# A change to a kernel

A Trainium2 kernel in Tile for eight cores. Each change is traced through the code before it is run; then its result is given, and at the end why.

## The inputs

From the reference program:

~~~python
D_MODEL = 2048
BATCH = 1
SEQ = 256
DEPTH = 2
GRID_W = 64
N_MIXERS = 2
HEAD_DIM = 128
A_HEADS = 16
A_KV_HEADS = 4
ROPE_THETA = 10000.0
A_Q_BLOCK = 128
A_QKV_WIDTH = (A_HEADS + 2 * A_KV_HEADS) * HEAD_DIM
B_GROUPS = ((128, 1), (512, 4), (2048, 16))
B_HEADS_PER_GROUP = 8
B_Q_BLOCK = 64
B_WIDTH = len(B_GROUPS) * B_HEADS_PER_GROUP * HEAD_DIM
B_QKV_WIDTH = 3 * B_WIDTH
REL_BUCKETS = 32
REL_MAX_DISTANCE = 1024
D_FF = 5632
CONV_WIDTH = 3
EPS = 1e-6
NEG_INF = -1e30
N_A_LAYERS = (DEPTH + 1) // 2
N_B_LAYERS = DEPTH // 2
kernel_name = "hybrid_axial_gqa_dilated_convffn_encoder"
_drawn_inputs = setup_float32
def setup_float32(seed: int = 0) -> dict:
    key = jax.random.key(0)
    ks = jax.random.split(key, 16)
    f32 = jnp.float32
    nrm = lambda k, shape, sc: jax.random.normal(k, shape, f32) * sc
    return {
        "x": jax.random.normal(ks[0], (BATCH, SEQ, D_MODEL), f32),
        "a_w_qkv": nrm(ks[1], (N_A_LAYERS, D_MODEL, A_QKV_WIDTH), D_MODEL ** -0.5),
        "a_w_o": nrm(ks[2], (N_A_LAYERS, A_HEADS * HEAD_DIM, D_MODEL), (A_HEADS * HEAD_DIM) ** -0.5),
        "a_q_gain": 1.0 + nrm(ks[3], (N_A_LAYERS, HEAD_DIM), 0.02),
        "a_k_gain": 1.0 + nrm(ks[4], (N_A_LAYERS, HEAD_DIM), 0.02),
        "b_w_qkv": nrm(ks[5], (N_B_LAYERS, D_MODEL, B_QKV_WIDTH), D_MODEL ** -0.5),
        "b_w_o": nrm(ks[6], (N_B_LAYERS, B_WIDTH, D_MODEL), B_WIDTH ** -0.5),
        "rel_bias": nrm(ks[7], (REL_BUCKETS, len(B_GROUPS) * B_HEADS_PER_GROUP), 0.5),
        "mix_norm": 1.0 + nrm(ks[8], (DEPTH, D_MODEL), 0.02),
        "ffn_norm": 1.0 + nrm(ks[9], (DEPTH, D_MODEL), 0.02),
        "w_up": nrm(ks[10], (DEPTH, D_MODEL, 2 * D_FF), D_MODEL ** -0.5),
        "conv_w": nrm(ks[11], (DEPTH, CONV_WIDTH, 2 * D_FF), CONV_WIDTH ** -0.5),
        "conv_b": nrm(ks[12], (DEPTH, 2 * D_FF), 0.01),
        "w_down": nrm(ks[13], (DEPTH, D_FF, D_MODEL), D_FF ** -0.5),
        "final_norm": 1.0 + nrm(ks[14], (D_MODEL,), 0.02),
    }
def setup_float32(seed=0):
    import zlib
    import numpy as np
    out = dict(_drawn_inputs(seed))
    spreads = {}
    factors = {'a_q_gain': 8.0,
     'a_k_gain': 8.0,
     'mix_norm': 8.0,
     'conv_b': 5.507,
     'final_norm': 21.625,
     'ffn_norm': 4.929,
     'rel_bias': 3.565}
    for name, (base, spread) in spreads.items():
        noise = np.random.default_rng([zlib.crc32(name.encode()), seed]).standard_normal(out[name].shape)
        drawn = base * np.exp(spread * noise) if base else spread * noise
        out[name] = __import__('jax').numpy.asarray(drawn.astype(out[name].dtype))
    for name, factor in factors.items():
        out[name] = (out[name] * factor).astype(out[name].dtype)
    return out
def setup_inputs():
    return {k: jnp.asarray(v).astype(jnp.bfloat16) for k, v in setup_float32(0).items()}
~~~

## The kernel

This version passes the check below.

~~~python
import math
import ml_dtypes
import numpy as np
import concourse.bass as bass
from concourse import mybir
BF = mybir.dt.bfloat16
F32 = mybir.dt.float32
F16 = mybir.dt.float16
I32 = mybir.dt.int32
ALU = mybir.AluOpType
ACTF = mybir.ActivationFunctionType
AX = mybir.AxisListType
G8 = [list(range(8))]
ALL = ("core_a", "core_b", "hbm")
EPS = 1e-6
SCALE = 128 ** -0.5
NEG = -1e30
FF = 704
def input_shard_spec():
    return {
        "a_w_o": (None, None, ALL),
        "b_w_o": (None, None, ALL),
        "w_down": (None, ALL, None),
        "ffn_norm": (None, ALL),
        "final_norm": (ALL,),
    }
def _bf(a):
    return np.ascontiguousarray(np.asarray(a, np.float32).astype(ml_dtypes.bfloat16))
def _bucket(rel):
    nb, max_exact = 16, 8
    base = np.where(rel > 0, nb, 0)
    n = np.abs(rel)
    nf = np.maximum(n, 1).astype(np.float32)
    large = max_exact + (
        np.log(nf / np.float32(max_exact)) / np.float32(math.log(1024 / max_exact)) * np.float32(nb - max_exact)
    ).astype(np.int32)
    large = np.minimum(large, nb - 1)
    return base + np.where(n < max_exact, n, large)
def _rope_tables():
    pos = np.arange(256)
    inv = (10000.0 ** (-np.arange(32, dtype=np.float64) / 32)).astype(np.float32)
    rows = (pos // 64).astype(np.float32)[:, None] * inv[None]
    cols = (pos % 64).astype(np.float32)[:, None] * inv[None]
    t = [np.cos(rows), np.cos(cols), np.sin(rows), np.sin(cols), -np.sin(rows), -np.sin(cols)]
    return np.stack(t, axis=1).astype(np.float32)
def kernel(tc, ins, outs):
    nc = tc.nc
    out = outs[0]
    ident_np = np.eye(128)
    c_ident = nc.inline_tensor(_bf(np.stack([ident_np, ident_np[::-1]], axis=1)), name="c_ident")
    c_rope = nc.inline_tensor(np.ascontiguousarray(_rope_tables().reshape(2, 128, 6, 32).transpose(1, 0, 2, 3)), name="c_rope")
    delta = np.arange(511) - 255
    oh = np.zeros((32, 512), np.float32)
    oh[_bucket(delta), np.arange(511)] = 1.0
    c_oh = nc.inline_tensor(_bf(oh), name="c_oh")
    mk = np.full((24, 512), NEG, np.float32)
    for g, dil in enumerate((1, 4, 16)):
        ok = (np.abs(delta) <= 64 * dil) & (delta % dil == 0)
        mk[g * 8:(g + 1) * 8, :511][:, ok] = 0.0
    c_mask = nc.inline_tensor(mk, name="c_mask")
    with tc.sbuf_pool(name="const", bufs=1) as cp, tc.sbuf_pool(name="wts", bufs=1) as wp, \
            tc.sbuf_pool(name="big", bufs=1) as bp, tc.sbuf_pool(name="work", bufs=2) as kp, \
            tc.psum_pool(name="ps", bufs=7) as pp, tc.psum_pool(name="pw", bufs=1) as pw, \
            tc.tile_pool(name="dr", bufs=1, space=bass.MemoryType.DRAM) as dp:
        def bank(shape=(128, 512), dt=F32, name="bk"):
            return pp.tile(list(shape), dt, name=name, tag="bk")
        chain = []
        def after(inst, on, why):
            tc.add_manual_dep(inst.ins, on.ins.name, mybir.DependencyInfo(mybir.DependencyClass.Sync, mybir.DependencyReason.DATA), reason=why)
        def load(out_, in_, depth=3):
            d = nc.sync.dma_start(out=out_, in_=in_)
            if len(chain) >= depth:
                after(d, chain[-depth], "pace")
            chain.append(d)
            return d
        gates = {}
        def opens(name, inst):
            for d in gates.pop(name, []):
                after(d, inst, name)
        ordered = tc.manual_schedule(engines={mybir.EngineType.PE, mybir.EngineType.DVE, mybir.EngineType.Activation, mybir.EngineType.SP})
        ordered.__enter__()
        x_sb = [bp.tile([128, 2048], BF, name=f"x_sb{t}", tag=("A", "A2")[t]) for t in range(2)]
        ident = cp.tile([128, 2, 128], BF, name="ident")
        idb = ident[:, 0, :]
        flip = ident[:, 1, :]
        grow0 = cp.tile([16, 128], BF, name="grow0")
        grow = cp.tile([8, 128], BF, name="grow")
        rope = bp.tile([128, 2, 6, 32], F32, name="rope", tag="oy0")
        gqk = cp.tile([128, 2, 128], BF, name="gqk")
        nc.sync.dma_start(out=x_sb[0][:], in_=ins["x"][0, 0:128, :])
        pid = nc.sync.partition_id()
        nc.scalar.dma_start(out=ident[:], in_=c_ident[:, :, :])
        nc.scalar.dma_start(out=grow0[:], in_=ins["mix_norm"][0, :].rearrange("(k p) -> k p", p=128))
        identf = cp.tile([128, 128], F32, name="identf")
        wqa = wp.tile([128, 16, 512], BF, name="wqa", tag="wqa")
        aq = ins["a_w_qkv"]
        kv = pid // 2
        chunks = ((0, 4), (4, 8), (8, 12), (12, 14), (14, 16))
        for c, (k0, k1) in enumerate(chunks):
            rows = slice(k0 * 128, k1 * 128)
            ks = slice(k0, k1)
            nc.sync.dma_start(out=wqa[:, ks, 0:256], in_=aq[0, rows, bass.ds(pid * 256, 256)].rearrange("(k p) c -> p k c", p=128))
            nc.sync.dma_start(out=wqa[:, ks, 256:384], in_=aq[0, rows, bass.ds(kv * 128 + 2048, 128)].rearrange("(k p) c -> p k c", p=128))
            nc.sync.dma_start(out=wqa[:, ks, 384:512], in_=aq[0, rows, bass.ds(kv * 128 + 2560, 128)].rearrange("(k p) c -> p k c", p=128))
            if c == 0:
                nc.sync.dma_start(out=x_sb[1][:], in_=ins["x"][0, 128:256, :])
            if c == 2:
                nc.sync.dma_start(out=gqk[:, 0, :], in_=ins["a_q_gain"][0, :].partition_broadcast(128))
                nc.sync.dma_start(out=gqk[:, 1, :], in_=ins["a_k_gain"][0, :].partition_broadcast(128))
                nc.sync.dma_start(out=rope[:], in_=c_rope[:, :, :, :])
        def small(out_, in_):
            nc.sync.dma_start(out=out_, in_=in_)
        xres = cp.tile([128, 2, 256], BF, name="xres")
        small(xres[:], ins["x"][0, :, bass.ds(pid * 256, 256)].rearrange("(t p) c -> p t c", p=128))
        small(grow[0:4, :], ins["ffn_norm"][:, :].rearrange("l (k p) -> (l k) p", p=128))
        small(grow[4:6, :], ins["mix_norm"][1, bass.ds(pid * 256, 256)].rearrange("(k p) -> k p", p=128))
        gfin = cp.tile([128, 256], BF, name="gfin")
        onesw = bp.tile([128, 512], BF, name="onesw", tag="warm")
        nc.vector.memset(onesw[:], 1.0)
        onesf = cp.tile([128, 128], F32, name="onesf")
        nc.vector.memset(onesf[:], 1.0)
        oneb = cp.tile([128, 1], BF, name="oneb")
        nc.vector.memset(oneb[:], 1.0)
        nhalf = cp.tile([128, 4], F32, name="nhalf")
        nc.vector.memset(nhalf[:], -0.5)
        dummy = cp.tile([128, 1], F32, name="dummy")
        def warm(n, cols=512):
            a = onesw[:, 0:128]
            wbank = pw.tile([128, 512], F32, name="wbank", tag="pw")
            for _ in range(n):
                nc.tensor.matmul(wbank[:, 0:cols], a, onesw[:, 0:cols], start=True, stop=True)
        def preload(func):
            nc.scalar.activation(dummy[:], nhalf[:, 0:1], func)
        idh = cp.tile([128, 128], F16, name="idh")
        nc.vector.tensor_copy(idh[:], idb)
        nc.gpsimd.tensor_copy(identf[:], idb)
        ssx = cp.tile([128, 2], F32, name="ssx")
        junk = bp.tile([128, 2048], BF, name="junk", tag="hx0")
        xT = [bp.tile([128, 16, 128], BF, name=f"xT{t}", tag=("B", "B2")[t]) for t in range(2)]
        wqs = wqa[:].bitcast(F16)
        gTa = cp.tile([128, 16], F32, name="gTa")
        pq = [bank(), bank()]
        def x_in(t):
            nc.scalar.activation(junk[:], x_sb[t][:], ACTF.Square, accum_out=ssx[:, t:t + 1])
            for gk in range(2):
                pt = bank([128, 8, 128], BF)
                for k in range(8):
                    kb = gk * 8 + k
                    nc.tensor.transpose(pt[:, k, :], x_sb[t][:, kb * 128:(kb + 1) * 128], idb)
                nc.vector.tensor_copy(xT[t][:, gk * 8:(gk + 1) * 8, :], pt[:])
        def qkv_mm(c, t):
            for kb in range(*chunks[c]):
                nc.tensor.matmul(pq[t][:], xT[t][:, kb, :], wqs[:, kb, :], start=kb == 0, stop=kb == 15)
        def fold(c):
            for kb in range(*chunks[c]):
                nc.vector.tensor_scalar(wqs[:, kb, :], wqa[:, kb, :], gTa[:, kb:kb + 1], None, ALU.mult)
        preload(ACTF.Exp)
        warm(8)
        x_in(0)
        pg = bank([128, 16], BF)
        nc.tensor.transpose(pg[:], grow0[:], idb[0:16, 0:16])
        nc.vector.tensor_copy(gTa[:], pg[:])
        fold(0)
        warm(5)
        qkv_mm(0, 0)
        x_in(1)
        qkv_mm(0, 1)
        tab = [bp.tile([128, 2, 3, 128], F32, name=f"tab{t}", tag=("act", "qkT")[t]) for t in range(2)]
        def tables(t):
            for hh, gi in ((0, 0), (2, 1)):
                g4 = gqk[:, gi, :].rearrange("p (a b c) -> p a b c", a=2, b=2)
                cv_ = tab[t][:, 0, hh, :].rearrange("p (a b c) -> p a b c", a=2, b=2)
                sv_ = tab[t][:, 1, hh, :].rearrange("p (a b c) -> p a b c", a=2, b=2)
                nc.gpsimd.tensor_tensor(cv_, rope[:, t, 0:2, :].unsqueeze(2).to_broadcast([128, 2, 2, 32]), g4, ALU.mult)
                nc.gpsimd.tensor_tensor(sv_, rope[:, t, 2:6, :].rearrange("p (b a) c -> p a b c", b=2), g4, ALU.mult)
            nc.scalar.copy(tab[t][:, :, 1, :], tab[t][:, :, 0, :])
        rstd = cp.tile([128, 2], F32, name="rstd")
        fold(1)
        for t in range(2):
            qkv_mm(1, t)
        epsv = cp.tile([128, 2], F32, name="epsv")
        nc.vector.tensor_scalar(rstd[:], ssx[:], 1.0 / 2048, EPS, ALU.mult, ALU.add)
        nc.vector.tensor_scalar(epsv[:], rstd[:], EPS, None, ALU.mult)
        nc.gpsimd.tensor_tensor(rstd[:], rstd[:], nhalf[:, 0:2], ALU.pow)
        fold(2)
        qkv_mm(2, 0)
        fold(3)
        qkv_mm(3, 0)
        qkv_mm(2, 1)
        fold(4)
        for t in range(2):
            tables(t)
        qkv_mm(4, 0)
        qkv_mm(3, 1)
        qkv_mm(4, 1)
        stok = cp.tile([128, 2], F32, name="stok")
        sinv = cp.tile([128, 2], F32, name="sinv")
        sbc = cp.tile([128, 256], F32, name="sbc")
        nc.vector.tensor_scalar(stok[:].bitcast(I32), rstd[:].bitcast(I32), 0x7F800000, None, ALU.bitwise_and)
        nc.vector.reciprocal(sinv[:], stok[:])
        dg0 = [kp.tile([128, 128], F32, name="dg") for _ in range(2)]
        for t in range(2):
            nc.vector.tensor_scalar(dg0[t][:], identf[:], stok[:, t:t + 1], None, ALU.mult)
        woa = [bp.tile([128, 8, 256], BF, name=f"woa{i}", tag=("A", "A2")[i]) for i in range(2)]
        crow = cp.tile([88, 128], BF, name="crow")
        cw = ins["conv_w"].rearrange("l t n -> (l t) n")
        cb = ins["conv_b"]
        aux = bp.tile([32, 2048], BF, name="aux", tag="B")
        oh_sb = aux[:, 0:512]
        ln = aux[0:24, 512:1024]
        mask_sb = aux[0:24, 1024:2048].bitcast(F32)
        rb = cp.tile([32, 24], BF, name="rb")
        smalls = []
        for gv in range(2):
            for lt in range(6):
                smalls.append((crow[gv * 30 + lt * 5:gv * 30 + lt * 5 + 5, :], cw[lt, bass.ds(pid * FF + gv * 5632, 640)].rearrange("(c p) -> c p", p=128)))
            smalls.append((crow[60:66, gv * 64:(gv + 1) * 64], cw[:, bass.ds(pid * FF + gv * 5632 + 640, 64)]))
            for l in range(2):
                smalls.append((crow[66 + gv * 10 + l * 5:71 + gv * 10 + l * 5, :], cb[l, bass.ds(pid * FF + gv * 5632, 640)].rearrange("(c p) -> c p", p=128)))
            smalls.append((crow[86:88, gv * 64:(gv + 1) * 64], cb[:, bass.ds(pid * FF + gv * 5632 + 640, 64)]))
        smalls += [(oh_sb, c_oh[:, :]), (mask_sb, c_mask[:, :]), (rb[:], ins["rel_bias"][:, :]), (gfin[:], ins["final_norm"][:].partition_broadcast(128))]
        def some_small(n):
            for _ in range(min(n, len(smalls))):
                small(*smalls.pop(0))
        def load_up(l):
            w = wp.tile([128, 16, 2 * FF], BF, name=f"wup{l}", tag="wup")
            w5 = wp.tile([128, 16, 128], BF, name=f"w5{l}", tag="w5")
            for r in range(8):
                for gv in range(2):
                    d = load(w[:, r * 2:(r + 1) * 2, gv * FF:(gv + 1) * FF],
                         ins["w_up"][l, r * 256:(r + 1) * 256, bass.ds(pid * FF + gv * 5632, FF)].rearrange("(k p) c -> p k c", p=128))
                    n = 2 * r + gv
                    if n >= (8, 8)[l]:
                        gates.setdefault(f"up{l}", []).append(d)
                    elif n >= 4:
                        gates.setdefault(("o0", "y0")[l], []).append(d)
                    some_small(2)
            return w, w5
        def load_down(l):
            w = wp.tile([128, 6, 2048], BF, name=f"wdn{l}", tag="wdn")
            for c in range(5):
                for h in range(2):
                    load(w[:, c, h * 1024:(h + 1) * 1024], ins["w_down"][l, c * 128:(c + 1) * 128, h * 1024:(h + 1) * 1024])
            load(w[0:64, 5, :], ins["w_down"][l, 640:704, :])
            return w
        for i in range(2):
            for h in range(2):
                load(woa[i][:, h * 4:h * 4 + 4], ins["a_w_o"][0, i * 1024 + h * 512:i * 1024 + h * 512 + 512].rearrange("(k p) c -> p k c", p=128))
                some_small(2)
        wup0 = load_up(0)
        some_small(99)
        qT = bp.tile([128, 3, 256], F32, name="qTa", tag="qTa")
        va = cp.tile([128, 2, 128], F16, name="va")
        cs = cp.tile([128, 2, 3], F32, name="cs")
        scq = cp.tile([128, 2, 2], F32, name="scq")
        nscq = cp.tile([128, 2, 2], F32, name="nscq")
        rq = [kp.tile([128, 3, 128], F32, name="t1", tag="wa") for _ in range(2)]
        rt = [kp.tile([128, 3, 128], F32, name="t2", tag="wb") for _ in range(2)]
        ptq = [bank([128, 2, 128], F32) for _ in range(2)]
        ptk = bank([128, 2, 128], F32)
        def head_ssq(t, heads):
            for hh in heads:
                nc.scalar.activation(junk[:, hh * 128:(hh + 1) * 128], pq[t][:, hh * 128:(hh + 1) * 128], ACTF.Square, accum_out=cs[:, t, hh:hh + 1])
        def rope_mul(t, h0, h1):
            n = h1 - h0
            qk = pq[t][:, h0 * 128:h1 * 128]
            nc.vector.tensor_tensor(rq[t][:, h0:h1], qk.rearrange("p (h d) -> p h d", h=n), tab[t][:, 0, h0:h1], ALU.mult)
            t2v = rt[t][:, h0:h1].rearrange("p h (a b c) -> p (h a) b c", a=2, b=2)
            qv = qk.rearrange("p (x b c) -> p x b c", x=2 * n, b=2)
            sgv = tab[t][:, 1, h0:h1].rearrange("p h (a b c) -> p (h a) b c", a=2, b=2)
            for b in range(2):
                nc.vector.tensor_tensor(t2v[:, :, b, :], qv[:, :, 1 - b, :], sgv[:, :, 1 - b, :], ALU.mult)
        def rope_add(t, h0, h1):
            nc.vector.tensor_tensor(rq[t][:, h0:h1], rq[t][:, h0:h1], rt[t][:, h0:h1], ALU.add)
        def head_rstd(h0, h1):
            c = cs[:, :, h0:h1]
            nc.vector.scalar_tensor_tensor(c, c, 1.0 / 128, epsv[:].unsqueeze(2).to_broadcast([128, 2, h1 - h0]), ALU.mult, ALU.add)
            nc.gpsimd.tensor_tensor(c, c, nhalf[:].rearrange("p (t h) -> p t h", t=2)[:, :, 0:h1 - h0], ALU.pow)
        def k_out(t):
            kk = kp.tile([128, 128], F32, name="kk", tag="dg")
            nc.vector.tensor_scalar(kk[:], rq[t][:, 2, :], cs[:, t, 2:3], None, ALU.mult)
            nc.tensor.transpose(ptk[:, t, :], kk[:], identf[:])
        def q_out(t):
            for hh in range(2):
                nc.tensor.transpose(ptq[t][:, hh, :], rq[t][:, hh, :], identf[:])
        def q_copy(t):
            cp_ = nc.scalar.copy if t == 0 else nc.vector.tensor_copy
            cp_(qT[:, 0:2, t * 128:(t + 1) * 128], ptq[t][:, 0:2])
        hres = cp.tile([128, 2, 256], F32, name="hres")
        gT = cp.tile([128, 8], F32, name="gT")
        prx = bank([128, 520], BF)
        prv = prx[:, 0:512].rearrange("p (j t f) -> p j t f", j=2, t=2)
        for t in range(2):
            for j in range(2):
                nc.tensor.transpose(prv[:, j, t, :], xres[:, t, j * 128:(j + 1) * 128], idb)
        nc.tensor.transpose(prx[:, 512:518], grow[0:6, :], idb[0:6, 0:6])
        pb0 = bank([128, 256], F32)
        for t in range(2):
            nc.tensor.matmul(pb0[:, t * 128:(t + 1) * 128], onesf[:], dg0[t][:], start=True, stop=True)
        def v_copy(t):
            nc.scalar.activation(va[:, t, :], pq[t][:, 384:512], ACTF.Copy, scale=rstd[:, t:t + 1])
        head_ssq(0, (2,))
        rope_mul(0, 0, 3)
        head_ssq(1, (2,))
        head_rstd(2, 3)
        rope_add(0, 0, 3)
        head_ssq(0, (0, 1))
        v_copy(0)
        warm(2)
        q_out(0)
        q_copy(0)
        rope_mul(1, 2, 3)
        rope_add(1, 2, 3)
        head_ssq(1, (0, 1))
        warm(1)
        k_out(0)
        k_out(1)
        nc.scalar.copy(qT[:, 2, :], ptk[:].rearrange("p t q -> p (t q)"))
        head_rstd(0, 2)
        nc.scalar.copy(sbc[:], pb0[:])
        nc.scalar.copy(hres[:], prx[:, 0:512].rearrange("p (j n) -> p j n", j=2))
        nc.scalar.copy(gT[:, 0:6], prx[:, 512:518])
        rope_mul(1, 0, 2)
        v_copy(1)
        rope_add(1, 0, 2)
        nc.vector.tensor_scalar(scq[:], cs[:, :, 0:2], SCALE, None, ALU.mult)
        nc.vector.tensor_scalar(nscq[:], scq[:], -1.0, None, ALU.mult)
        def allgather(dst, src, stream):
            with tc.collective(replica_groups=G8, shared_outs=[dst], sems=1, stream=stream) as cc:
                (recv,) = cc.sems
                inc = cc.remote_dma_broadcast_einops(dst, src, remote_sem=recv, repeat="R p f -> S p R f")
                cc.wait_inc(recv, inc, acquire=[dst])
        def alltoall(dst, src, stream):
            with tc.collective(replica_groups=G8, shared_outs=[dst], sems=1, stream=stream) as cc:
                (recv,) = cc.sems
                inc = cc.remote_dma_broadcast_einops(dst, src, remote_sem=recv, rearrange="R p (S f) -> S p R f")
                cc.wait_inc(recv, inc, acquire=[dst])
        psc = [None, None]
        pA = [kp.tile([128, 2, 256], F16, name="pA", tag="wa") for _ in range(2)]
        mxA = cp.tile([128, 2, 2], F32, name="mxA")
        lsA = cp.tile([128, 2, 2], F32, name="lsA")
        pTA = [kp.tile([128, 2, 2, 128], F16, name="pT", tag="wb") for _ in range(2)]
        def a_max(t, hh):
            m = mxA[:, t, hh:hh + 1]
            nc.vector.tensor_reduce(m, psc[t][hh][:], AX.X, ALU.max)
            nc.vector.tensor_tensor(m, m, nscq[:, t, hh:hh + 1], ALU.mult)
            nc.scalar.activation(pA[t][:, hh, :], psc[t][hh][:], ACTF.Exp, bias=m, scale=scq[:, t, hh:hh + 1], accum_out=lsA[:, t, hh:hh + 1])
        def a_norm(t, hh):
            nc.vector.reciprocal(lsA[:, t, hh:hh + 1], lsA[:, t, hh:hh + 1])
            nc.vector.tensor_scalar(pA[t][:, hh, :], pA[t][:, hh, :], lsA[:, t, hh:hh + 1], None, ALU.mult)
        oall = [None, None]
        def a_tail(t):
            a_tail1(t)
            a_tail2(t)
        def a_tail1(t):
            pt = [bank([128, 2, 128], F16) for _ in range(2)]
            for kb in range(2):
                for hh in range(2):
                    nc.tensor.transpose(pt[kb][:, hh, :], pA[t][:, hh, kb * 128:(kb + 1) * 128], idh[:])
            nc.vector.tensor_copy(pTA[t][:, 0], pt[0][:])
            nc.scalar.copy(pTA[t][:, 1], pt[1][:])
        def a_tail2(t):
            po = bank([128, 256], F32)
            for kb in range(2):
                nc.tensor.matmul(po[:], va[:, kb, :], pTA[t][:, kb].rearrange("p h q -> p (h q)"), start=kb == 0, stop=kb == 1)
            osend = kp.tile([128, 256], F16, name="osend", tag="wc")
            opens(f"o{t}", nc.vector.tensor_copy(osend[:], po[:]))
            orecv = bp.tile([128, 8, 256], F16, name=f"oall{t}", tag=f"oy{t}")
            allgather(orecv[:], osend[:], f"s{t}")
            oall[t] = orecv
        def a_scores(t):
            psc[t] = [bank([128, 256], F32) for _ in range(2)]
            for hh in range(2):
                nc.tensor.matmul(psc[t][hh][:], qT[:, hh, t * 128:(t + 1) * 128], qT[:, 2, :], start=True, stop=True)
        a_scores(0)
        q_out(1)
        warm(3)
        a_max(0, 0)
        a_max(0, 1)
        q_copy(1)
        a_scores(1)
        a_norm(0, 0)
        a_norm(0, 1)
        a_tail1(0)
        a_max(1, 0)
        a_tail2(0)
        a_max(1, 1)
        a_norm(1, 0)
        a_norm(1, 1)
        warm(10)
        hx = []
        def wo_a(t, between=None):
            wo_stage(lambda kb: woa[kb // 8][:, kb % 8], oall[t], 2, t, lambda r, m: 2 * r + m, 0, f"s{t + 2}", hx, "up0", between)
        def wo_mm(w, xall, nper, t, kb_of, between=None):
            pha = bank([128, 512], F32)
            ph = [pha[:, 0:128], pw.tile([128, 128], F32, name="phb", tag="pw")[:]]
            for j in range(2):
                nc.tensor.matmul(ph[j], identf[:], hres[:, j, t * 128:(t + 1) * 128], start=True, stop=False)
            for j in range(2):
                n = 0
                for r in range(8):
                    for m in range(nper):
                        nc.tensor.matmul(ph[j], w(kb_of(r, m))[:, j * 128:(j + 1) * 128], xall[:, r, m * 128:(m + 1) * 128],
                                         start=False, stop=n == 8 * nper - 1)
                        n += 1
                if j == 0 and between is not None:
                    between()
            return ph, pha[:, 256:257]
        def wo_stage(w, xall, nper, t, kb_of, gain_col, stream, hd, gate, between=None):
            ph, pss = wo_mm(w, xall, nper, t, kb_of, between)
            steps = wo_rest(ph, pss, t, gain_col, stream, hd, gate)
            next(steps)
            if t == 0:
                next(steps)
            else:
                trail.append(steps)
        trail = []
        def send_hx1():
            next(trail.pop())
        def wo_rest(ph, pss, t, gain_col, stream, hd, gate):
            msg = kp.tile([128, 258], F16, name="msg", tag="msgj0")
            sq = kp.tile([128, 2, 128], BF, name="sq", tag="sqj0")
            ts = slice(t * 128, (t + 1) * 128)
            for j in range(2):
                nc.scalar.activation(sq[:, j, :], ph[j], ACTF.Square)
                nc.vector.scalar_tensor_tensor(msg[:, j * 128:(j + 1) * 128], ph[j], gT[:, gain_col + j:gain_col + j + 1], sbc[:, ts], ALU.mult, ALU.mult)
                nc.vector.tensor_copy(hres[:, j, ts], ph[j])
            yield
            for j in range(2):
                mm = nc.tensor.matmul(pss, sq[:, j, :], oneb[:], start=j == 0, stop=j == 1)
            nc.scalar.copy(msg[:, 256:258].bitcast(F32), pss)
            recv = bp.tile([128, 8, 258], F16, name=f"hx{t}", tag=f"hx{t}")
            allgather(recv[:].bitcast(F32), msg[:].bitcast(F32), stream)
            hd.append(recv)
            yield
        def rstd_row(recv_ssq, dst_row, t):
            nc.vector.tensor_reduce(dst_row, recv_ssq, AX.X, ALU.add)
            nc.vector.tensor_scalar(dst_row, dst_row, 1.0 / 2048, EPS, ALU.mult, ALU.add)
            nc.gpsimd.tensor_tensor(dst_row, dst_row, nhalf[:, 0:1], ALU.pow)
            nc.vector.tensor_tensor(dst_row, dst_row, sinv[:, t:t + 1], ALU.mult)
        def rstd_diag(dst_row):
            dg = kp.tile([128, 128], F32, name="dg")
            nc.vector.tensor_scalar(dg[:], identf[:], dst_row, None, ALU.mult)
            return dg
        def rstd_bc(dg, dst_col):
            pb = bank([128, 128], F32)
            nc.tensor.matmul(pb[:], onesf[:], dg[:], start=True, stop=True)
            nc.scalar.copy(dst_col, pb[:])
        def ssq_view(recv, off):
            return recv[:, :, off:off + 2].bitcast(F32).rearrange("p r o -> p (r o)")
        def up_stage(l, hx, w, hooks):
            rrow = kp.tile([128, 2], F32, name="rrow")
            rbc = kp.tile([128, 256], F32, name="rbc")
            pu = [bank([128, 2, 256], F32) for _ in range(6)]
            def lhs(i, gv, kb):
                if i < 5:
                    return w[0][:, kb, gv * FF + i * 128:gv * FF + (i + 1) * 128]
                return w[1][:, kb, :]
            act = bp.tile([128, 6, 256], F16, name=f"act{l}", tag="act")
            for r in range(8):
                for gv in range(2):
                    nc.vector.tensor_copy(w[1][:, 2 * r:2 * r + 2, gv * 64:(gv + 1) * 64], w[0][:, 2 * r:2 * r + 2, gv * FF + 640:gv * FF + 704])
                if r in hooks:
                    hooks[r]()
                if r == 7:
                    rstd_row(ssq_view(hx[1], 256), rrow[:, 1:2], 1)
                    dgs.append(rstd_diag(rrow[:, 1:2]))
                for i in range(6):
                    for gv in range(2 if i < 5 else 1):
                        for j in range(2):
                            mu = nc.tensor.matmul(pu[i][:, gv, 0:128], lhs(i, gv, 2 * r + j), hx[0][:, r, j * 128:(j + 1) * 128],
                                                  start=r == 0 and j == 0 and gv == 0, stop=r == 7 and j == 1, skip_group_check=True)
                            opens(f"up{l}", mu)
                if r == 1:
                    rstd_row(ssq_view(hx[0], 256), rrow[:, 0:1], 0)
                    dgs = [rstd_diag(rrow[:, 0:1])]
            rstd_bc(dgs[0], rbc[:, 0:128])
            order = (5, 0, 1, 2, 3, 4)
            st = {}
            def wcol(i, gv, tap):
                if i < 5:
                    col = gv * 30 + l * 15 + tap * 5 + i if tap < 3 else 66 + gv * 10 + l * 5 + i
                else:
                    col = 60 + l * 3 + tap if tap < 3 else 86 + l
                return cvT[:, col:col + 1]
            def conv1(i):
                for gv in range(2 if i < 5 else 1):
                    us = kp.tile([128, 256], F32, name=f"us{gv}")
                    nc.vector.tensor_tensor(us[:], pu[i][:, gv, :], rbc[:], ALU.mult)
                    c = kp.tile([128, 256], F32, name=f"cv{gv}", bufs=3)
                    bias = wcol(i, gv, 3) if i == 5 else 0.0
                    nc.scalar.activation(c[:], us[:], ACTF.Identity, bias=bias, scale=wcol(i, gv, 1))
                    d = None
                    if i in (0, 1, 2, 3):
                        d = kp.tile([128, 256], F32, name=f"cd{gv}", tag=("wa", "wb")[gv])
                        nc.scalar.activation(d[:], us[:], ACTF.Identity, scale=wcol(i, gv, 2))
                    st[i, gv] = (us, c, d)
            def conv2(i):
                for gv in range(2 if i < 5 else 1):
                    us, c, d = st[i, gv]
                    nc.vector.scalar_tensor_tensor(c[:, 1:256], us[:, 0:255], wcol(i, gv, 0), c[:, 1:256], ALU.mult, ALU.add)
                    if d is not None:
                        nc.gpsimd.tensor_tensor(c[:, 0:255], c[:, 0:255], d[:, 1:256], ALU.add)
                    else:
                        nc.vector.scalar_tensor_tensor(c[:, 0:255], us[:, 1:256], wcol(i, gv, 2), c[:, 0:255], ALU.mult, ALU.add)
            def silu(i):
                c = st[i, 0][1]
                if i < 5:
                    nc.scalar.activation(c[:], c[:], ACTF.Silu, bias=wcol(i, 0, 3))
                else:
                    nc.scalar.activation(c[0:64, :], c[0:64, :], ACTF.Silu)
                    vl = kp.tile([128, 256], F32, name="vl", tag="wc")
                    nc.scalar.copy(vl[0:64, :], c[64:128, :])
                    st[i, 1] = vl
            def glu(i):
                c = st[i, 0][1]
                if i < 5:
                    nc.vector.scalar_tensor_tensor(act[:, i, :], st[i, 1][1][:], wcol(i, 1, 3), c[:], ALU.add, ALU.mult)
                else:
                    nc.vector.tensor_tensor(act[0:64, 5, :], c[0:64, :], st[i, 1][0:64, :], ALU.mult)
            for n, i in enumerate(order):
                for gv in range(2 if i < 5 else 1):
                    for r in range(8):
                        for j in range(2):
                            nc.tensor.matmul(pu[i][:, gv, 128:256], lhs(i, gv, 2 * r + j), hx[1][:, r, j * 128:(j + 1) * 128],
                                             start=False, stop=r == 7 and j == 1, skip_group_check=True)
                    if n == 0 and gv == 0:
                        rstd_bc(dgs[1], rbc[:, 128:256])
                if n > 1:
                    silu(order[n - 2])
                conv1(i)
                if n > 0:
                    conv2(order[n - 1])
                if n > 1:
                    glu(order[n - 2])
            silu(order[4])
            conv2(order[5])
            glu(order[4])
            silu(order[5])
            glu(order[5])
            return act
        def down_mm(j, act, w, pd, cs_):
            for c in cs_:
                for s_ in range(8):
                    np_ = 64 if c == 5 else 128
                    nc.tensor.matmul(pd[s_ // 2][:, s_ % 2, :], w[0:np_, c, s_ * 256 + j * 128:s_ * 256 + (j + 1) * 128], act[0:np_, c, :],
                                     start=c == 5 and s_ % 2 == 0, stop=c == 4, skip_group_check=True)
        def down_send(l, j, pd):
            snd = bp.tile([128, 8, 256], F16, name=f"snd{l}{j}", tag="B" if j == 0 else "B2")
            for s2 in range(4):
                if s2 % 2 == 0:
                    nc.scalar.copy(snd[:, 2 * s2:2 * s2 + 2, :], pd[s2][:])
                else:
                    last = nc.vector.tensor_copy(snd[:, 2 * s2:2 * s2 + 2, :], pd[s2][:])
            opens(f"snd{j}", last)
            rcv = bp.tile([128, 8, 256], F16, name=f"rcv{l}{j}", tag="A" if j == 0 else "A2")
            alltoall(rcv[:], snd[:].rearrange("p s f -> p (s f)"), f"s{j}")
            return rcv
        def down_reduce(j, rcv, gain_col):
            pr = bank([128, 256], F32)
            nc.tensor.matmul(pr[:], identf[:], hres[:, j, :], start=True, stop=False)
            for r in range(8):
                nc.tensor.matmul(pr[:], idh[:], rcv[:, r, :], start=False, stop=r == 7)
            msg = kp.tile([128, 260], F16, name=f"msgj{j}")
            sq = kp.tile([128, 256], BF, name=f"sqj{j}")
            def square():
                nc.scalar.activation(sq[:], pr[:], ACTF.Square)
            if j == 1:
                square()
            mm = nc.vector.scalar_tensor_tensor(msg[:, 0:256], pr[:], gT[:, gain_col + j:gain_col + j + 1], sbc[:], ALU.mult, ALU.mult)
            if j == 0:
                square()
            nc.vector.tensor_copy(hres[:, j, :], pr[:])
            return msg, sq
        def ssq_mm(sqs):
            pss = bank([128, 2], F32)
            for t in range(2):
                for j in range(2):
                    nc.tensor.matmul(pss[:, t:t + 1], sqs[j][:, t * 128:(t + 1) * 128], oneb[:], start=j == 0, stop=j == 1)
            return pss
        wo_a(0)
        a_tail1(1)
        a_tail2(1)
        preload(ACTF.Silu)
        cvT = cp.tile([128, 88], F32, name="cvT")
        lines = dp.tile([24, 512], BF, name="lines")
        def mid0():
            pc = bank([128, 88], BF)
            warm(2)
            nc.tensor.transpose(pc[:], crow[:], idb[0:88, 0:88])
            nc.vector.tensor_copy(cvT[:], pc[:])
            pl = bank([24, 512], F32)
            nc.tensor.matmul(pl[:], rb[:], oh_sb, start=True, stop=True)
            nc.vector.tensor_tensor(ln, pl[:], mask_sb, ALU.add)
        mid0()
        warm(8)
        wdn = load_down(0)
        small(lines[:], ln)
        act = up_stage(0, hx, wup0, {3: lambda: wo_a(1), 4: send_hx1})
        wqb = wp.tile([128, 16, 9, 128], BF, name="wqb", tag="wqb")
        wqv = wqb[:].rearrange("p (r j) n c -> p r j n c", j=2)
        for j in range(2):
            for j9 in ((0, 1, 3, 4, 6, 7, 2, 5, 8) if j == 0 else (1, 4, 7, 0, 3, 6, 2, 5, 8)):
                src = ins["b_w_qkv"][0, :, bass.ds(pid * 128 + j9 * 1024, 128)].rearrange("(r j p) c -> p r j c", j=2, p=128)
                for h in range(2):
                    d = load(wqv[:, h * 4:h * 4 + 4, j, j9, :], src[:, h * 4:h * 4 + 4, j, :], depth=4)
                    if j == 1 and j9 in (0, 3, 6, 2, 5, 8):
                        gates.setdefault("snd1", []).append(d)
        mflip = cp.tile([128, 3, 384], BF, name="mflip")
        for g in range(3):
            base_ap = lines[bass.ds(pid + g * 8, 1), 0:384]
            small(mflip[:, g, :], bass.AP(base_ap.tensor, base_ap.offset, [[1, 128], [1, 384]], dep_tracking_offset=0))
        wob = wp.tile([128, 24, 256], BF, name="wob", tag="wqa")
        for c in range(4):
            d = load(wob[:, c * 6:(c + 1) * 6], ins["b_w_o"][0, c * 768:(c + 1) * 768].rearrange("(k p) c -> p k c", p=128))
            gates.setdefault("qkv1", []).append(d)
        preload(ACTF.Exp)
        wup1 = load_up(1)
        pd = [bank([128, 2, 256], F32) for _ in range(4)]
        down_mm(0, act, wdn, pd, (5, 0, 1, 2, 3, 4))
        rcv0 = down_send(0, 0, pd)
        pd = [bank([128, 2, 256], F32) for _ in range(4)]
        down_mm(1, act, wdn, pd, (5, 0, 1, 2))
        msg0, sq0 = down_reduce(0, rcv0, 4)
        hj = [bp.tile([128, 8, 256], F16, name="hj0", tag="hx0"), bp.tile([128, 8, 260], F16, name="hj1", tag="hx1")]
        allgather(hj[0][:].bitcast(F32), msg0[:, 0:256].bitcast(F32), "s2")
        down_mm(1, act, wdn, pd, (3, 4))
        rcv1 = down_send(0, 1, pd)
        wdn = load_down(1)
        pqk = [bank([128, 2, 256], F32) for _ in range(3)]
        pv = [bank([128, 384], F32) for _ in range(2)]
        def qk_mm(j, g, c, c0=0, c1=256):
            for r in range(8):
                mm = nc.tensor.matmul(pqk[g][:, c, c0:c1], wqb[:, 2 * r + j, 3 * g + c, :], hj[j][:, r, c0:c1],
                                      start=j == 0 and c == 0 and c0 == 0 and r == 0, stop=j == 1 and r == 7, skip_group_check=True)
                if j == 1:
                    opens("qkv1", mm)
        def v_mm(j, t):
            for r in range(8):
                nc.tensor.matmul(pv[t][:].rearrange("p (g d) -> p g d", g=3), hj[j][:, r, t * 128:(t + 1) * 128],
                                 wqb[:, 2 * r + j, :, :].rearrange("p (g c) d -> p g c d", c=3)[:, :, 2, :],
                                 start=j == 0 and r == 0, stop=j == 1 and r == 7)
        warm(4)
        for g in range(2):
            qk_mm(0, g, 0, 0, 128)
            qk_mm(0, g, 1)
        msg1, sq1 = down_reduce(1, rcv1, 4)
        qk_mm(0, 2, 0, 0, 128)
        pss = ssq_mm((sq0, sq1))
        nc.vector.tensor_copy(msg1[:, 256:260].bitcast(F32), pss[:])
        allgather(hj[1][:].bitcast(F32), msg1[:].bitcast(F32), "s3")
        qk_mm(0, 2, 1)
        v_mm(0, 0)
        v_mm(0, 1)
        rrow = kp.tile([128, 2], F32, name="rrow")
        rbc = kp.tile([128, 256], F32, name="rbc")
        sv = hj[1][:, :, 256:260].bitcast(F32)
        dgs = []
        for t in range(2):
            rstd_row(sv[:, :, t], rrow[:, t:t + 1], t)
            dgs.append(rstd_diag(rrow[:, t:t + 1]))
        qkT = bp.tile([128, 3, 2, 256], F16, name="qkT", tag="qkT")
        vb = bp.tile([128, 2, 3, 128], F16, name="vb", tag="qTa")
        rbq = kp.tile([128, 256], F32, name="rbq", tag="cv0", bufs=3)
        def k_scale(g):
            nc.vector.tensor_tensor(qkT[:, g, 1, :], pqk[g][:, 1, :], rbc[:], ALU.mult)
        def q_scale(g, t):
            ts = slice(t * 128, (t + 1) * 128)
            nc.vector.tensor_tensor(qkT[:, g, 0, ts], pqk[g][:, 0, ts], rbq[:, ts], ALU.mult)
        for g in range(3):
            qk_mm(1, g, 1)
        for t in range(2):
            rstd_bc(dgs[t], rbc[:, t * 128:(t + 1) * 128])
        nc.vector.tensor_scalar(rbq[:], rbc[:], SCALE, None, ALU.mult)
        for g in range(3):
            qk_mm(1, g, 0, 0, 128)
            k_scale(g)
            q_scale(g, 0)
        psA = [None, None]
        psB = [None, None]
        pB = [kp.tile([128, 3, 256], F16, name="pB", tag="wa") for _ in range(2)]
        lsB = [None, None]
        def b_scores(t):
            psA[t] = bank([128, 2, 256], F32)
            psB[t] = bank([128, 256], F32)
            for g in range(3):
                dst = psA[t][:, g, :] if g < 2 else psB[t][:]
                nc.tensor.matmul(dst, qkT[:, g, 0, t * 128:(t + 1) * 128], qkT[:, g, 1, :], start=True, stop=False)
                nc.tensor.matmul(dst, flip, mflip[:, g, 128 - 128 * t:384 - 128 * t], start=False, stop=True)
        def b_max(t):
            mx3 = kp.tile([128, 2], F32, name="mx3")
            nc.vector.tensor_reduce(mx3[:, 0:1], psA[t][:], AX.XY, ALU.max)
            nc.vector.tensor_reduce(mx3[:, 1:2], psB[t][:], AX.X, ALU.max)
            mx = kp.tile([128, 1], F32, name="mxB")
            nc.vector.tensor_reduce(mx[:], mx3[:], AX.X, ALU.max)
            nc.vector.tensor_scalar(mx[:], mx[:], -1.0, None, ALU.mult)
            lsB[t] = kp.tile([128, 2], F32, name="lsB")
            nc.scalar.activation(pB[t][:, 0:2, :], psA[t][:], ACTF.Exp, bias=mx[:], accum_out=lsB[t][:, 0:1])
            nc.scalar.activation(pB[t][:, 2, :], psB[t][:], ACTF.Exp, bias=mx[:], accum_out=lsB[t][:, 1:2])
        def b_norm(t):
            l1 = kp.tile([128, 1], F32, name="l1")
            nc.vector.tensor_tensor(l1[:], lsB[t][:, 0:1], lsB[t][:, 1:2], ALU.add)
            nc.vector.reciprocal(l1[:], l1[:])
            nc.vector.tensor_scalar(pB[t][:], pB[t][:], l1[:], None, ALU.mult)
        yall = [None, None]
        pTB = [None, None]
        def b_tail1(t):
            pt = [bank([128, 2, 2, 128], F16), bank([128, 2, 128], F16)]
            pT = kp.tile([128, 3, 2, 128], F16, name="pTB", tag="wb")
            for g in range(3):
                for kb in range(2):
                    dst = pt[0][:, g, kb, :] if g < 2 else pt[1][:, kb, :]
                    nc.tensor.transpose(dst, pB[t][:, g, kb * 128:(kb + 1) * 128], idh[:])
            nc.vector.tensor_copy(pT[:, 0:2], pt[0][:])
            nc.scalar.copy(pT[:, 2], pt[1][:])
            pTB[t] = pT
        def b_tail2(t):
            pT = pTB[t]
            po = bank([128, 3, 128], F32)
            for g in range(3):
                for kb in range(2):
                    nc.tensor.matmul(po[:, g, :], vb[:, kb, g, :], pT[:, g, kb, :], start=kb == 0, stop=kb == 1)
            ysend = kp.tile([128, 384], F16, name="ysend", tag="wc")
            mm = nc.vector.tensor_copy(ysend[:], po[:].rearrange("p g q -> p (g q)"))
            opens(f"y{t}", mm)
            yall[t] = bp.tile([128, 8, 384], F16, name=f"yall{t}", tag=f"oy{t}")
            allgather(yall[t][:], ysend[:], f"s{t}")
        def v_out(t):
            nc.scalar.activation(vb[:, t].rearrange("p g d -> p (g d)"), pv[t][:], ACTF.Copy, scale=rrow[:, t:t + 1])
        warm(2)
        b_scores(0)
        b_max(0)
        for t in range(2):
            v_mm(1, t)
            v_out(t)
        b_norm(0)
        b_tail1(0)
        for g in range(2):
            qk_mm(0, g, 0, 128, 256)
        b_tail2(0)
        qk_mm(0, 2, 0, 128, 256)
        for g in range(3):
            qk_mm(1, g, 0, 128, 256)
            q_scale(g, 1)
        hx = []
        def wo_b(t, between=None):
            wo_stage(lambda kb: wob[:, kb], yall[t], 3, t, lambda r, m: m * 8 + r, 2, f"s{t + 2}", hx, "up1", between)
        b_scores(1)
        b_max(1)
        b_norm(1)
        wo_b(0)
        b_tail1(1)
        b_tail2(1)
        preload(ACTF.Silu)
        warm(5)
        stf = cp.tile([128, 2], F32, name="stf")
        eps2 = cp.tile([128, 2], F32, name="eps2")
        nc.vector.tensor_scalar(stf[:], stok[:], 2048 ** -0.5, None, ALU.mult)
        nc.vector.tensor_tensor(eps2[:], stok[:], stok[:], ALU.mult)
        nc.vector.tensor_scalar(eps2[:], eps2[:], EPS / 8, None, ALU.mult)
        act = up_stage(1, hx, wup1, {3: lambda: wo_b(1), 4: send_hx1})
        def fdown_mm(t, pd, cs_):
            for c in cs_:
                for q in range(4):
                    np_ = 64 if c == 5 else 128
                    nc.tensor.matmul(pd[q][:], act[0:np_, c, t * 128:(t + 1) * 128], wdn[0:np_, c, q * 512:(q + 1) * 512], start=c == 5, stop=c == 4)
        def fsend(t, pd):
            snd = bp.tile([128, 8, 256], F16, name=f"fsnd{t}", tag=("B", "B2")[t])
            for q in range(4):
                src = pd[q][:].rearrange("p (s f) -> p s f", s=2)
                if q % 2 == 0:
                    nc.scalar.copy(snd[:, 2 * q:2 * q + 2, :], src)
                else:
                    nc.vector.tensor_copy(snd[:, 2 * q:2 * q + 2, :], src)
            rcv = bp.tile([128, 8, 256], F16, name=f"frcv{t}", tag=("A", "A2")[t])
            alltoall(rcv[:], snd[:].rearrange("p s f -> p (s f)"), f"s{t}")
            return rcv
        def fresid(t):
            pr = [bank([128, 128], F32) for _ in range(2)]
            for j in range(2):
                nc.tensor.matmul(pr[j][:], hres[:, j, t * 128:(t + 1) * 128], identf[:], start=True, stop=False)
            return pr
        def freduce(t, pr, rcv):
            fin = kp.tile([128, 262], F16, name="fin", tag="wc")
            nc.vector.tensor_copy(fin[:, 260:262].bitcast(F32), eps2[:, t:t + 1])
            ssq = fin[:, 256:260].bitcast(F32)
            for j in range(2):
                for r in range(8):
                    nc.tensor.matmul(pr[j][:], idh[:], rcv[:, r, j * 128:(j + 1) * 128], start=False, stop=r == 7)
            def scale(j):
                nc.vector.scalar_tensor_tensor(fin[:, j * 128:(j + 1) * 128], pr[j][:], stok[:, t:t + 1], gfin[:, j * 128:(j + 1) * 128], ALU.mult, ALU.mult)
            def square(j):
                nc.scalar.activation(junk2[:], pr[j][:], ACTF.Square, scale=stf[:, t:t + 1], accum_out=ssq[:, j:j + 1])
            scale(0)
            square(1)
            square(0)
            scale(1)
            frecv = bp.tile([128, 8, 262], F16, name=f"frecv{t}", tag=f"hx{t}")
            allgather(frecv[:].bitcast(F32), fin[:].bitcast(F32), f"s{t + 2}")
            return frecv
        def fout(t, frecv):
            fr = kp.tile([128, 1], F32, name="fr")
            nc.vector.tensor_reduce(fr[:], frecv[:, :, 256:262].bitcast(F32), AX.XY, ALU.add)
            nc.gpsimd.tensor_tensor(fr[:], fr[:], nhalf[:, 0:1], ALU.pow)
            osb = bp.tile([128, 2048], BF, name=f"osb{t}", tag=("oy0", "oy1")[t])
            for n, (a, b) in enumerate(((0, 2), (2, 5), (5, 8))):
                cols = slice(a * 256, b * 256)
                nc.vector.tensor_scalar(osb[:, cols].rearrange("p (r f) -> p r f", r=b - a), frecv[:, a:b, 0:256], fr[:], None, ALU.mult)
                q = nc.scalar if n == 1 else nc.sync
                q.dma_start(out=out[0, t * 128:(t + 1) * 128, cols], in_=osb[:, cols])
        junk2 = kp.tile([128, 128], BF, name="junk2", tag="dg")
        pd = [bank([128, 512], F32) for _ in range(4)]
        fdown_mm(0, pd, (5, 0, 1, 2, 3, 4))
        rcv0 = fsend(0, pd)
        pd = [bank([128, 512], F32) for _ in range(4)]
        fdown_mm(1, pd, (5,))
        pr0 = fresid(0)
        fdown_mm(1, pd, (0, 1))
        fr0 = freduce(0, pr0, rcv0)
        fdown_mm(1, pd, (2, 3, 4))
        rcv1 = fsend(1, pd)
        pr1 = fresid(1)
        warm(8)
        fout(0, fr0)
        fr1 = freduce(1, pr1, rcv1)
        fout(1, fr1)
        ordered.__exit__(None, None, None)
~~~

## The check

Each version is built for the chip and then run in the instruction-level simulator with its race detector on. The run must end, and the outputs must be finite and agree with the reference within bounds. A version can fail by a data race, a semaphore race, a deadlock, NaN or inf, wrong values, a read of memory that it has not written, or a refusal by the build. The simulator fills memory that was never written with NaN and refuses most reads of bytes that still belong to an earlier tile. Tile gives a tile its slot at its first write; tiles of one tag take their slots in the order in which the code first writes them, while other ready work may be reordered; a deadlock over slots is found when the kernel is built.

## Change 1, to the kernel above

~~~diff
--- before.py
+++ after.py
@@ -184,9 +184,9 @@
         nc.gpsimd.tensor_tensor(rstd[:], rstd[:], nhalf[:, 0:2], ALU.pow)
         fold(2)
         qkv_mm(2, 0)
+        qkv_mm(2, 1)
         fold(3)
         qkv_mm(3, 0)
-        qkv_mm(2, 1)
         fold(4)
         for t in range(2):
             tables(t)
@@ -212,12 +212,13 @@
         rb = cp.tile([32, 24], BF, name="rb")
         smalls = []
         for gv in range(2):
-            for lt in range(6):
-                smalls.append((crow[gv * 30 + lt * 5:gv * 30 + lt * 5 + 5, :], cw[lt, bass.ds(pid * FF + gv * 5632, 640)].rearrange("(c p) -> c p", p=128)))
-            smalls.append((crow[60:66, gv * 64:(gv + 1) * 64], cw[:, bass.ds(pid * FF + gv * 5632 + 640, 64)]))
-            for l in range(2):
-                smalls.append((crow[66 + gv * 10 + l * 5:71 + gv * 10 + l * 5, :], cb[l, bass.ds(pid * FF + gv * 5632, 640)].rearrange("(c p) -> c p", p=128)))
-            smalls.append((crow[86:88, gv * 64:(gv + 1) * 64], cb[:, bass.ds(pid * FF + gv * 5632 + 640, 64)]))
+            cols = slice(gv * 64, (gv + 1) * 64)
+            main = bass.ds(pid * FF + gv * 5632, 640)
+            tail = bass.ds(pid * FF + gv * 5632 + 640, 64)
+            smalls.append((crow[gv * 30:gv * 30 + 30, :].rearrange("(l c) p -> l c p", l=6), cw[:, main].rearrange("l (c p) -> l c p", p=128)))
+            smalls.append((crow[60:66, cols], cw[:, tail]))
+            smalls.append((crow[66 + gv * 10:76 + gv * 10, :].rearrange("(l c) p -> l c p", l=2), cb[:, main].rearrange("l (c p) -> l c p", p=128)))
+            smalls.append((crow[86:88, cols], cb[:, tail]))
         smalls += [(oh_sb, c_oh[:, :]), (mask_sb, c_mask[:, :]), (rb[:], ins["rel_bias"][:, :]), (gfin[:], ins["final_norm"][:].partition_broadcast(128))]
         def some_small(n):
             for _ in range(min(n, len(smalls))):
@@ -230,9 +231,9 @@
                     d = load(w[:, r * 2:(r + 1) * 2, gv * FF:(gv + 1) * FF],
                          ins["w_up"][l, r * 256:(r + 1) * 256, bass.ds(pid * FF + gv * 5632, FF)].rearrange("(k p) c -> p k c", p=128))
                     n = 2 * r + gv
-                    if n >= (8, 8)[l]:
+                    if n >= 8:
                         gates.setdefault(f"up{l}", []).append(d)
-                    elif n >= 4:
+                    elif n >= (6, 4)[l]:
                         gates.setdefault(("o0", "y0")[l], []).append(d)
                     some_small(2)
             return w, w5
~~~

### Trace

1. The diff, hunk by hunk.
 - Hunk 1 moves `qkv_mm(2, 1)` ahead of `fold(3)`. It touches the PE order, bank `pq[1]`, `xT[1]` and `wqs` blocks 8 to 11.
 - Hunk 2 replaces the six per-row `cw` loads and two per-layer `cb` loads of each `gv` with one load each. It touches `crow`, the length of `smalls`, the names `cols`, `main` and `tail`, and where later smalls fall on the SP queue.
 - Hunk 3 writes `n >= 8` for `n >= (8, 8)[l]` and `n >= (6, 4)[l]` for `n >= 4`. It touches the gates `up0`, `up1`, `o0` and `y0`.

2. Hunk 1, accumulation order. `chunks` gives blocks 0-4, 4-8, 8-12, 12-14, 14-16, and each call uses `start=kb == 0, stop=kb == 15`. For t=1 the new call order is (0,1), (1,1), (2,1), (3,1), (4,1), so kb runs 0 to 15 with one start and one stop. For t=0 it is also 0 to 15. `pq[0]` and `pq[1]` are separate `bank()` tiles of 2 KiB each, so one group's `start` clears no bits of the other. The numbers are unchanged.

3. Hunk 1, does (2,1) read folded weights? It reads `wqs[:, 8:12]`, written by `fold(2)`, which still precedes it. The view `wqa[:].bitcast(F16)` aliases the tile, so each fold is an in-place write that Tile tracks. On PE the call now stands before `qkv_mm(3, 0)`. It needs only chunk 2 and `xT[1]`, and `x_in(1)` comes earlier. `fold(3)` on DVE writes blocks 12 and 13, which (2,1) does not read. No cycle can form: nothing that chunk 2 needs lies behind chunk 3.

4. Hunk 2, row coverage. For gv=0, `crow[0:30]` viewed as (l=6, c=5) puts row l*5+c from `cw[l, main]` block c. For l=0, c=0 that is row 0; for l=3, c=2 row 17; for l=5, c=4 row 29. The old form wrote `gv*30 + lt*5` plus 0 to 4, the same rows. gv=1 gives 30 to 59. The bias load writes 66 to 75 and 76 to 85, as `66 + gv*10 + l*5` did. Rows 60:66 and 86:88 each get columns 0:64 and 64:128. All 88 rows read by `nc.tensor.transpose(pc[:], crow[:], ...)` are covered, and `wcol` indexes them the same way.

5. Hunk 2, shapes. The source `cw[:, main]` is [6, 640], viewed as [6, 5, 128]; the destination is [6, 5, 128]. For the bias both are [2, 5, 128]. 640 = 5*128 exactly. The last inner run as written is 128 contiguous bf16, 256 bytes, so there are at most 30 runs, far under the descriptor limit. `main` and `tail` are each used by two slices and hold only an offset and a size. `cols` meets only a parameter of `warm` and a local of `fout`, so nothing is captured wrongly.

6. Hunk 2, is the SBUF side legal? The destination's steps in rows are [5, 6], [1, 5], then [1 element, 128]. The second dim steps whole partitions. The Trainium skill, on DMA rules, warns that an SBUF-side pattern whose non-leading dim steps partitions builds and runs but mis-addresses, because the partition comes from dim 0 only. Taken literally, l=0, c=1 would land in partition 0, 256 bytes past row 0's start, and row 1 would stay unwritten; `pc` would then carry NaN to the copy into `cvT`.

7. Does that reading certainly apply? Here 5 rows times count 6 over 1 row times count 5 is a single uniform run: rows 0 to 29 in order, so the pair equals one leading dim [1 row, 30]. That differs from the skill's example `(k p) f -> p k f`, whose order cannot be folded. Once folded, the SBUF side is 30 partitions of 128 elements, and the source keeps its three dims [6], [5], [128] in the same element order. Whether the builder folds before emission is not in the printed lines, and whether the simulator walks an unfolded pattern flat or along the partition is not stated. The element mapping by the access pattern itself is right; the risk stays open and is the largest in this change.

8. Hunk 2, the queue. `smalls` had 2*(6+1+2+1)+4 = 24 entries and now has 2*4+4 = 12. The `woa` loops pop 4*2 = 8, which are all the `crow` loads. `load_up(0)` pops `oh_sb` and `mask_sb` after n=0, then `rb` and `gfin` after n=1. Before, those came after n=6 and n=7, behind gated loads.

9. Can the earlier `oh_sb` load block SP for ever? `aux` has tag "B", whose holder is `xT[0]`; its last reader is `qkv_mm(4, 0)`. That needs `fold(4)` and the `wqa` chunk loads, all earlier on SP, plus `gTa` from the scalar queue. `woa` took "A" and "A2" already after `x_sb`. So the load waits for work that needs nothing behind it. `mid0` reads `oh_sb`, `mask_sb` and `rb` under the same names, later; tracked dependencies order them. `load_up(1)` finds `smalls` empty and pops nothing, as the earlier `some_small(99)` already ensured.

10. Hunk 3, the gates. For l=0: n=0 to 5 are ungated, n=6 and 7 wait on `o0`, n=8 to 15 on `up0`. For l=1: n=4 to 7 wait on `y0`, n from 8 on `up1`, as before. `opens("o0", ...)` still finds a list, now with two entries. It is attached to the `osend` copy of `a_tail2(0)`, which needs no `wup0` bytes.

11. Does loosening n=4 and 5 uncover a hazard? They write rows of the first "wup" tile, whose slot has no earlier holder. `w5` is written by DVE copies from `w[0]`, tracked as reads. `load` still ties each load to `chain[-3]`. Loads 8 to 15 wait on `up0`, opened by the first `up_stage` matmul, in trip r=0, which reads blocks 0 and 1 from loads 0 and 1. In that trip the `w5` copies for r=0 need only those loads too. Trip r=4 needs loads 8 and 9, and of the `up_stage` matmuls these wait only on one of trip 0. The SP queue behind `up0` holds `load_down(0)` and `lines`, needed only later. The allgathers of `a_tail2` on `s0` and `s1` have no wait on the two freed loads. No deadlock follows.

12. Weighing. Hunks 1 and 3 keep numbers and order intact, and hunk 2 covers the same rows with the same bytes. The riskiest new access is the `crow` destination split as `(l c) p -> l c p`. Its rows are consecutive, so it names the same set as `crow[gv * 30:gv * 30 + 30, :]`. If the split is emitted unfolded and walked inside a partition, unwritten `crow` rows would be met first at the transpose in `mid0`. The forecast leans to a pass, with that reservation.

Verdict before the run: it passes the check (chance of passing: 62 in 100).

### Result

The version read memory that it had not written, or went out of bounds.

~~~text
concourse.bass_interp.WorkerFailure: Worker process crashed during simulation: 1 (exit code 1), 2 (exit code 1), 3 (exit code 1), 4 (exit code 1), 5 (exit code 1), 6 (exit code 1), 7 (exit code 1), 8 (exit code 1)
Worker 1 raised ValueError: crow_310: access pattern [[640, 6], [1, 640]] at element offset 0, with 2-byte elements, spans bytes [0, 1280) of each partition, counted from the tensor's first byte there, but the tensor's bytes there are [0, 256). On trn2 a run past the end does not wrap into the next partition: it lands on whatever is allocated after the tensor in the same one. Keep the access inside the tensor, or allocate one tensor that covers the whole range
(The other workers' errors are in this exception's `raised`, and on stderr.)
~~~

## Trying a fix

Step 6 found this. In `crow_310`, a 128-element step with count 5 joins the 128-element run: `[1, 640]` spans 1280 bytes against 256, and `[640, 6]` steps five rows. The bias split repeats it. Whole source rows fit a 640-wide destination; one transpose per block then restores columns.

~~~diff
--- before.py
+++ after.py
@@ -203,5 +203,5 @@
             nc.vector.tensor_scalar(dg0[t][:], identf[:], stok[:, t:t + 1], None, ALU.mult)
         woa = [bp.tile([128, 8, 256], BF, name=f"woa{i}", tag=("A", "A2")[i]) for i in range(2)]
-        crow = cp.tile([88, 128], BF, name="crow")
+        crow = bp.tile([16, 768], BF, name="crow", tag="B2")
         cw = ins["conv_w"].rearrange("l t n -> (l t) n")
         cb = ins["conv_b"]
@@ -213,11 +213,11 @@
         smalls = []
         for gv in range(2):
-            cols = slice(gv * 64, (gv + 1) * 64)
+            cols = slice(640 + gv * 64, 640 + (gv + 1) * 64)
             main = bass.ds(pid * FF + gv * 5632, 640)
             tail = bass.ds(pid * FF + gv * 5632 + 640, 64)
-            smalls.append((crow[gv * 30:gv * 30 + 30, :].rearrange("(l c) p -> l c p", l=6), cw[:, main].rearrange("l (c p) -> l c p", p=128)))
-            smalls.append((crow[60:66, cols], cw[:, tail]))
-            smalls.append((crow[66 + gv * 10:76 + gv * 10, :].rearrange("(l c) p -> l c p", l=2), cb[:, main].rearrange("l (c p) -> l c p", p=128)))
-            smalls.append((crow[86:88, cols], cb[:, tail]))
+            smalls.append((crow[gv * 8:gv * 8 + 6, 0:640], cw[:, main]))
+            smalls.append((crow[0:6, cols], cw[:, tail]))
+            smalls.append((crow[gv * 8 + 6:gv * 8 + 8, 0:640], cb[:, main]))
+            smalls.append((crow[6:8, cols], cb[:, tail]))
         smalls += [(oh_sb, c_oh[:, :]), (mask_sb, c_mask[:, :]), (rb[:], ins["rel_bias"][:, :]), (gfin[:], ins["final_norm"][:].partition_broadcast(128))]
         def some_small(n):
@@ -480,8 +480,6 @@
             st = {}
             def wcol(i, gv, tap):
-                if i < 5:
-                    col = gv * 30 + l * 15 + tap * 5 + i if tap < 3 else 66 + gv * 10 + l * 5 + i
-                else:
-                    col = 60 + l * 3 + tap if tap < 3 else 86 + l
+                row = l * 3 + tap if tap < 3 else 6 + l
+                col = i * 16 + gv * 8 + row if i < 5 else 80 + row
                 return cvT[:, col:col + 1]
             def conv1(i):
@@ -589,5 +587,7 @@
             pc = bank([128, 88], BF)
             warm(2)
-            nc.tensor.transpose(pc[:], crow[:], idb[0:88, 0:88])
+            for c in range(5):
+                nc.tensor.transpose(pc[:, c * 16:(c + 1) * 16], crow[:, c * 128:(c + 1) * 128], idb[0:16, 0:16])
+            nc.tensor.transpose(pc[:, 80:88], crow[0:8, 640:768], idb[0:8, 0:8])
             nc.vector.tensor_copy(cvT[:], pc[:])
             pl = bank([24, 512], F32)
~~~

Each destination now has one row per partition and stays inside 1536 bytes. The eight loads remain, and 5*16+8 columns fill `cvT`. A wider `crow` could overfill the nearly full SBUF, so it takes the 4096-byte "B2" slot between `xT[1]` and `snd01`. Its loads then wait for `qkv_mm(4, 1)`, whose inputs stand earlier on SP. Column mapping and that slot wait are the remaining risks; both look sound. Chance of passing: 86 in 100.

The patched version passed the check.

The run confirms that row-per-partition destinations clear the refusal; the patched version was not run on a chip. The patch cures the fault and keeps one load per block. It gives up an overlap: the `crow` loads wait for `xT[1]`'s last reader, with later SP loads behind them. The forecast's "whose inputs stand earlier on SP" is too wide: `ident` and `grow0` come through `nc.scalar.dma_start`. No run tested hunks 1 and 3 alone.

## Why change 1 failed

The rule comes from the DMA page of the Trainium skill: a non-leading dim of an SBUF-side pattern must not step partitions. The same page lists the consequence as a rule of its own: a run past the tensor's end inside a partition does not wrap into the next one.

Before the change each load wrote a plain 2-D slice of `crow` whose dim 0 steps one row. A chip would be harmed as well: the skill says such a DMA builds, runs and puts the data in unrelated SBUF bytes.

The trace in hindsight. Step 7 went wrong. Step 6 had already stated the deciding rule and even placed `l=0, c=1` 256 bytes past row 0's start. Step 7 then set it aside: "the pair equals one leading dim [1 row, 30]". The step admits that no printed line shows l and c being merged, yet the forecast leaned on it, although the view was written to keep l as its own leading dim. The skill's rule, which exempts a destination walked through a DGE shape register, asks whether a later dim steps whole partitions, and c does. Its example's order gives no exemption.

Step 4's row coverage therefore holds only for flat indexing, which the chip does not follow, and step 12's "hunk 2 covers the same rows with the same bytes" repeats that error.

Step 12 also misplaced the failure. It expected unwritten rows at the transpose in `mid0`, but the access itself is out of bounds, before any reader. The counts in steps 8 and 11 recount correctly.

To carry over. When several row-block DMAs are merged by splitting the row axis of an SBUF tile, check that only dim 0 steps partitions and that all later dims together stay within one row's bytes.
